# A change to a kernel

A Trainium2 kernel in raw Bass. Each change is traced through the code before it is run; then its result is given, and at the end why.

## The inputs

From the reference program:

~~~python
D_MODEL = 2048
BATCH = 1
SEQ = 1024
DEPTH = 1
DEC_BATCH = 8
DEC_SEQ = 4
PAST_LEN = 8192
PAGE_SIZE = 128
ML_H = 4
ML_W = D_MODEL // 2
ML_DH = ML_W // ML_H
SA_H = 4
SA_W = D_MODEL // 4
SA_DH = SA_W // SA_H
MEM_H = 4
MEM_W = D_MODEL // 4
MEM_DH = MEM_W // MEM_H
MIX_W = ML_W + SA_W + MEM_W
IDX_H = 8
IDX_D = 64
IDX_SCALE = (IDX_H * IDX_D) ** -0.5
TOPK_MAX = 256
N_MEM = 256
CHUNK = 64
Q_BLOCK = 128
ROPE_THETA = 10000.0
EPS = 1e-6
F32 = jnp.float32
IN_SPLITS = (
    ('ml_q', ML_W), ('ml_k', ML_W), ('ml_v', ML_W), ('ml_o', ML_W), ('ml_z', ML_W),
    ('ml_i', ML_H), ('ml_f', ML_H),
    ('sa_q', SA_W), ('sa_k', SA_W), ('sa_v', SA_W), ('sa_z', SA_W),
    ('idx_q', IDX_H * IDX_D), ('idx_k', IDX_D), ('idx_w', IDX_H),
    ('mem_q', MEM_W), ('mem_z', MEM_W),
)
IN_W = sum(w for _, w in IN_SPLITS)
kernel_name = 'hymba_mlstm_dsa_memory_decode_step'
_drawn_inputs = setup_inputs
def setup_inputs(seed: int = 0) -> dict:
    key = jax.random.key(seed)
    ks = jax.random.split(key, 24)
    n_pages = PAST_LEN // PAGE_SIZE
    n_used = DEC_BATCH * n_pages
    n_pool = n_used + (n_used + 3) // 4
    def nrm(k, shape, s=1.0):
        return s * jax.random.normal(k, shape, F32)
    page_table = jax.random.permutation(ks[10], n_pool)[:n_used].reshape(DEC_BATCH, n_pages).astype(jnp.int32)
    b_gates = jnp.concatenate([nrm(ks[14], (DEPTH, ML_H), 0.1), 3.0 + nrm(ks[15], (DEPTH, ML_H), 0.5)], axis=-1)
    return {
        'x_prompt': nrm(ks[0], (BATCH, SEQ, D_MODEL)),
        'x_sample': nrm(ks[1], (DEC_BATCH, DEC_SEQ, D_MODEL)),
        'state_mlstm_C': nrm(ks[2], (DEPTH, DEC_BATCH, ML_H, ML_DH, ML_DH), 0.05),
        'state_mlstm_n': nrm(ks[3], (DEPTH, DEC_BATCH, ML_H, ML_DH), 0.5),
        'state_mlstm_m': nrm(ks[4], (DEPTH, DEC_BATCH, ML_H)),
        'cache_k': nrm(ks[5], (DEPTH, n_pool, PAGE_SIZE, SA_H, SA_DH)),
        'cache_v': nrm(ks[6], (DEPTH, n_pool, PAGE_SIZE, SA_H, SA_DH)),
        'cache_kidx': nrm(ks[7], (DEPTH, n_pool, PAGE_SIZE, IDX_D)),
        'cache_mem_k': nrm(ks[8], (DEPTH, DEC_BATCH, N_MEM, MEM_H, MEM_DH)),
        'cache_mem_v': nrm(ks[9], (DEPTH, DEC_BATCH, N_MEM, MEM_H, MEM_DH)),
        'page_table': page_table,
        'mem_prompt': nrm(ks[11], (BATCH, N_MEM, D_MODEL)),
        'g_pre': 1.0 + nrm(ks[12], (DEPTH, D_MODEL), 0.05),
        'w_in': nrm(ks[13], (DEPTH, D_MODEL, IN_W), D_MODEL ** -0.5),
        'b_gates': b_gates,
        'g_head': 1.0 + nrm(ks[16], (DEPTH, ML_W), 0.05),
        'w_mem_k': nrm(ks[17], (DEPTH, D_MODEL, MEM_W), D_MODEL ** -0.5),
        'w_mem_v': nrm(ks[18], (DEPTH, D_MODEL, MEM_W), D_MODEL ** -0.5),
        'g_mem': 1.0 + nrm(ks[19], (DEPTH, D_MODEL), 0.05),
        'w_out': nrm(ks[20], (DEPTH, MIX_W, D_MODEL), MIX_W ** -0.5),
        'g_post': 1.0 + nrm(ks[21], (DEPTH, D_MODEL), 0.05),
    }
def setup_inputs(seed=0):
    import zlib
    import numpy as np
    out = dict(_drawn_inputs(seed))
    spreads = {}
    factors = {}
    for name, (base, spread) in spreads.items():
        noise = np.random.default_rng([zlib.crc32(name.encode()), seed]).standard_normal(out[name].shape)
        drawn = base * np.exp(spread * noise) if base else spread * noise
        out[name] = jnp.asarray(drawn.astype(out[name].dtype))
    for name, factor in factors.items():
        out[name] = (out[name] * factor).astype(out[name].dtype)
    return out
~~~

## The kernel

This version passes the check below. Parts that the changes do not touch are left out, as marked.

~~~python
import math
from contextlib import ExitStack
import numpy as np
import concourse.bass as bass
from concourse import mybir
F32 = mybir.dt.float32
I32 = mybir.dt.int32
U32 = mybir.dt.uint32
BF16 = mybir.dt.bfloat16
ALU = mybir.AluOpType
ACT = mybir.ActivationFunctionType
AX = mybir.AxisListType.X
P = 128
D = 2048
KT = D // P
SEQ = 1024
# ... lines 17 to 19 left out
QT = SEQ // P
# ... lines 21 to 26 left out
IDX_H, IDX_D = 8, 64
# ... lines 28 to 33 left out
C_Q, C_K, C_V, C_O, C_Z = (ML_W * j for j in range(5))
# ... lines 35 to 43 left out
T_Q, T_K, T_MQ, T_IQ, T_IK, T_SLOTS = 0, 4, 8, 12, 16, 17
NEG = -3.0e38
# ... lines 46 to 69 left out
class Program:
# ... lines 71 to 80 left out
    def run(self, stage):
        with ExitStack() as self.stage:
            self.in_stage = []
            stage(self)
            with self.nc.Block() as block:
                @block.sync
                def _(sp):
                    for s in self.in_stage:
                        sp.sem_clear(s)
    def sems(self, name, n):
        return [self.sem(f"{name}{j}") for j in range(n)]
    def sb(self, name, shape, dt=F32, at=None):
        return (at or self.outer).enter_context(self.nc.sbuf_tensor(name, shape, dt))
    def ps(self, name, shape, at, dt=F32):
        return at.enter_context(self.nc.psum_tensor(name, shape, dt))
    def scratch(self, name, shape, dt=F32):
        return self.nc.dram_tensor(name, shape, dt, kind="Internal").ap()
# ... lines 98 to 110 left out
class Gates:
    def __init__(self, k, st, wide):
        S = k.sem
# ... lines 114 to 119 left out
    def load(self, sp):
        k, ins, g_in = self.k, self.k.ins, self.loaded
        gi, gf, _, _, _, _, rst, isf = self.tables
        bg, m0, *_ = self.small
        for c, dst in ((C_I, gi), (C_F, gf)):
# ... lines 125 to 129 left out
    def store(self, sp):
        k, outs = self.k, self.k.outs
        gi, gf, lf, bb, mm, t1, _, _ = self.tables
# ... lines 133 to 140 left out
    def scalar(self, act, step):
        nc, g_abs, g_act = self.k.nc, self.steps, self.acted
        gi, _, lf, _, mm, t1, _, _ = self.tables
# ... lines 144 to 181 left out
        for (x, cs, n), (y, _, _) in zip(chunks(mm), chunks(bb)):
# ... lines 183 to 193 left out
        for (x, cs, n), (y, _, _), (z, _, _), (w, _, _) in zip(chunks(lf), chunks(bb), chunks(gi), chunks(gf)):
# ... lines 195 to 201 left out
class FirstProjection:
    MEM_K, MEM_V = -1, -2
    BLOCKS = [[(C_IQ, 288), (C_I, 8)], [(MEM_K, HW)], [(C_IQ + 288, 296)], [(MEM_V, HW)]]
# ... lines 205 to 217 left out
        at = 0
        for c0, n in self.BLOCKS[b]:
# ... lines 220 to 223 left out
    def quarter(self, w, j):
# ... lines 225 to 246 left out
def project_index(k):
    nc, ins, outs = k.nc, k.ins, k.outs
    S = k.sem
# ... lines 250 to 263 left out
    with ExitStack() as st:
        bank = [k.ps(f"bank{j}", [P, 512], st) for j in range(P_BANKS)]
# ... lines 266 to 269 left out
        area = k.area
# ... lines 271 to 289 left out
        at = 7 * TOK
# ... lines 291 to 322 left out
        def _(sp):
# ... lines 324 to 329 left out
            def load_first(part):
                s, dst = weights_of_piece(0, part)
                for c0, lo, hi in fp.pieces_of(0, 0, fp.WIDTH[0]):
                    sp.dma_start(dst[:, :, lo:hi], k.w_in_v[:, s, c0:c0 + hi - lo]).then_inc(w_first[part], 16)
            def load_w(b, part):
                c0, wd = fp.BLOCKS[b][0]
                s, dst = weights_of_piece(b, part)
# ... lines 337 to 342 left out
            def store(m):
# ... lines 344 to 346 left out
                c0 = fp.BLOCKS[b][0][0]
# ... lines 348 to 352 left out
                if t == QT:
                    for j in range(4):
                        lo, hi = fp.quarter(wd, j)
# ... lines 356 to 364 left out
            def load_r(n):
# ... lines 366 to 370 left out
                for dst, src in ((ix[0:r, u, :, :].rearrange("p h d -> p (h d)"), k.proj[rs, C_IQ:C_IW]),
                                 (cs2[0:r, u, :, :], ins["rot64"][rs, :, :])):
                    sp.dma_start(dst, src).then_inc(r_loaded[u], 16)
# ... lines 374 to 426 left out
        def _(pool):
# ... lines 428 to 435 left out
            for n in range(N_TILES):
                r0, r = fp.rows(n)
                who, dst = ("prompt", slice(r0, r0 + r)) if n < QT else ("sample", slice(0, NS))
                pool.wait_ge(ix_done, n + 1)
                nc.gpsimd.dma_start(outs[f"{who}_kidx"][dst, :], rix[0:r, IDX_H, :]).then_inc(kidx_stored, 16)
# ... lines 441 to 447 left out
        def _(dve):
# ... lines 449 to 483 left out
        def _(act):
# ... lines 485 to 497 left out
            def evacuate(m):
# ... lines 499 to 501 left out
                if fp.TILES[m][1] < QT:
                    nc.scalar.activation(pout[:, j, 0:wd], src[:, 0:wd], ACT.Copy).then_inc(copied, 1)
                else:
# ... lines 505 to 507 left out
                    nc.scalar.activation(pout[:, j, 0:last], src[:, 0:last], ACT.Copy).then_inc(copied, 1)
            def keep_group(n, g):
# ... lines 510 to 514 left out
                nc.scalar.activation(keep_at[0:m, s:s + wd, 0:r],
                                     rbank[g][0:m, 0:wd * P].rearrange("p (h q) -> p h q", q=P)[:, :, 0:r],
                                     ACT.Copy).then_inc(g_kept, 1)
# ... lines 518 to 521 left out
                act.dma_start(k.headT[:, T_IQ:T_IK, at_], keep_at[:, 0:4, 0:r]).then_inc(r_stored, 16)
                act.dma_start(k.headT[0:IDX_D, T_IK, at_], keep_at[0:IDX_D, 4, 0:r]).then_inc(r_stored, 16)
# ... lines 524 to 545 left out
        def _(pe):
# ... lines 547 to 568 left out
            def multiply(m, extra):
                b, t = fp.TILES[m]
                wd, dst, prior = width(m), bank_of(m), bank_before(m)
# ... lines 572 to 578 left out
                for c in range(KT):
# ... lines 580 to 587 left out
                    elif t == QT:
                        for j in range(4):
                            lo, hi = fp.quarter(wd, j)
# ... lines 591 to 613 left out
class Quads:
# ... lines 615 to 622 left out
        self.PLACES = [dict(zip(("X", "21", "12", "22"), (ring[(i - n) % 4] for i in range(4))), **{"11": 1})
                       for n in range(self.N)]
    def column(self, n):
        return self.ORDER[n][0]
    def function(self, n):
# ... lines 628 to 630 left out
    def shaped(self, n):
        return self.function(n) != ACT.Copy
    def shaped_before(self, n):
        return sum(self.shaped(i) for i in range(n))
    def uses(self, n, name):
        j = self.PLACES[n][name]
        return sum(self.PLACES[i][x] == j for i in range(n + 1) for x in ("11", "21", "12", "22"))
LIMITS_IN, MERGE_IN, START_IN, IDS_IN, ROTARY_IN, DOTS_IN = 4, 5, 7, 8, 9, 12
def select(k):
    nc, ins, outs = k.nc, k.ins, k.outs
    S = k.sem
    fq = Quads()
    const, small, pick_in = S("select_consts"), S("select_small"), S("pick_loaded")
    pages = k.pages
    pages_turned, kt_a, kt_v = S("pages_turned"), S("keysT_by_act"), S("keysT_by_dve")
    unit_turned, dotted, relu_s, summed = S("unit_turned"), S("unit_dotted"), S("unit_relu"), S("unit_summed")
    qz_ready, s_copied = S("qz_wz_ready"), S("decode_scores_copied")
    ki_in, q_in, q_free = S("kiT_loaded"), k.sems("qiT_loaded", 2), S("qiT_free")
    dots, relus, accs, biased = S("dots_ready"), S("relu_ready"), S("score_summed"), S("score_biased")
    order_sem = S("select_dve_order")
    causal_ready, sel_ready, (sel_out,) = S("causal_ready"), S("selection_ready"), k.queue_sems("selection_stored", 1)
    (causal_out,) = k.queue_sems("causal_stored", 1)
    counted, bias_set, limits_set, search_sem = k.sems("span_counted", 2), k.sems("search_bias_set", 2), S("limits_set"), S("search_order")
    cand_ready, starts_ready, list_ready, gc_ready = (
# ... lines 655 to 658 left out
    q_loaded, product, decoded = k.sems("quarter_loaded", 5), S("product_ready"), S("quad_decode_ready")
    first_read, sums_read, decode_read = S("first_products_read"), S("sums_read"), S("quad_decode_copied")
    w_sums, x_sums, shaped = S("weight_sums"), S("row_sums"), S("quad_shaped")
    quad_out, decode_out = k.sems("quad_stored", 4), S("quad_decode_stored")
    r_loaded, mq_in, sa_done, sa_ord = k.sems("rot_loaded", 2), S("dec_mq_loaded"), S("sa_rotated"), S("sa_rotary_order")
# ... lines 664 to 668 left out
    UNITS = 32
# ... lines 670 to 680 left out
    with ExitStack() as st:
        bank = [k.ps(f"sbank{j}", [P, 512], st) for j in range(8)]
        rbank = bank[5:7]
        pout = k.sb("pout_b", [P, 6, 512], at=st)
# ... lines 685 to 690 left out
        relu = flat[:, 0:2048].rearrange("p (m n) -> p m n", n=512)
# ... lines 692 to 695 left out
        kiT = pout[:, 4:6, :].rearrange("p a n -> p (a n)")
        qiT = spare[:, :].rearrange("p (u j n) -> p u j n", u=2, n=P)
        causal = spare[:, :].rearrange("p (t n) -> p t n", t=2)
# ... lines 699 to 703 left out
        iw = k.sb("iw", [P, 6, IDX_H], at=st)
        pick = k.sb("pick_sb", [P, 2, 8], at=st)
        nbias = k.sb("nbias", [P, DEC_T], at=st)
        kpos = k.sb("kpos_sb", [P, 512], at=st)
        qrel = k.sb("qrel_sb", [P, 2 * QT], at=st)
# ... lines 709 to 732 left out
        parts = (slice(0, 3), slice(3, 6))
# ... lines 734 to 738 left out
        cut = k.sb("cut", [P, 6], at=st)
        signs = [spare[:, 512 * j:512 * (j + 1)].bitcast(BF16) for j in range(2)]
        scratch, prefix = ss[:, 1024:2048], spare
# ... lines 742 to 747 stand in the diff
        rqk = f2[:, 0:1024].rearrange("p (h d) -> p h d", d=DH)
        ta = f2[:, 1024:2048].rearrange("p (a h d) -> p a h d", a=2, d=DH // 2)
        cs = spare[:, 512:768].rearrange("p (u a d) -> p u a d", u=2, a=2)
# ... lines 751 to 753 left out
        def items():
            for j in range(2):
                yield j, 2 + j, j, 0, (3 + j) * P
# ... lines 757 to 762 stand in the diff
            return range(3 * (n - ROTARY_IN), 3 * (n - ROTARY_IN) + 3) if 0 <= n - ROTARY_IN < 3 else ()
        def turned_before(n, phase):
            if phase in (3, 5) and rotated_in(n):
                return [rotated_in(n)[(phase - 3) // 2]]
            if phase == 1 and rotated_in(n - 1):
# ... lines 768 to 770 left out
        def _(sp):
            sp.dma_start(pick[:, :, :], ins["pick"].rearrange("p (s c) -> p s c", s=2)).then_inc(pick_in, 16)
            for s2 in range(2):
                half = slice(64 * s2, 64 * s2 + 64)
                for par in range(2):
                    sp.dma_start(qi4[half, par, :, :], k.headT[64 * par:64 * par + 64, T_IQ:T_IK, SEQ:TOK]
                                 ).then_inc(const, 16)
            sp.dma_start(ktn[0:64, :], k.headT[0:IDX_D, T_IK, SEQ:TOK]).then_inc(const, 16)
            for s2 in range(2):
                sp.dma_start(kiT[64 * s2:64 * s2 + 64, :], k.headT[0:IDX_D, T_IK, 0:SEQ]).then_inc(ki_in, 16)
            for name, dst in (("new_bias", nbias), ("qrel", qrel), ("slot0", slot0), ("cand_base", cbase)):
                sp.dma_start(dst[:], ins[name][:, :]).then_inc(small, 16)
            sp.dma_start(kpos[:], ins["kpos"][0:1, :].partition_broadcast(P)).then_inc(small, 16)
            sp.dma_start(new0[:], ins["new_ids"][0:1, 0:2 * NS].partition_broadcast(P)).then_inc(small, 16)
            sp.dma_start(iw[:, :, :], k.proj[2 * P:SEQ, C_IW:C_MQ].rearrange("(i p) h -> p i h", p=P)
                         ).then_inc(small, 16)
            for tile, u in ((2, 0), (3, 1)):
                sp.dma_start(qiT[:, u, :, :], k.headT[:, T_IQ:T_IK, tile * P:(tile + 1) * P]).then_inc(q_in[u], 16)
            def load_quarter(n, name):
                j = fq.PLACES[n][name]
                c, h = int(name[0]) - 1, int(name[1]) - 1
                c0 = fq.column(n) + 256 * h
                sp.dma_start(quarter[j], k.w_in_v[:, 8 * c:8 * c + 8, c0:c0 + 256]).then_inc(q_loaded[j], 16)
            load_quarter(0, "11")
            load_quarter(0, "21")
            sp.wait_ge(pages_turned, 3)
            load_quarter(0, "12")
            load_quarter(0, "22")
            for tile in range(4, QT):
                sp.wait_ge(q_free, tile - 3)
                sp.dma_start(qiT[:, tile % 2, :, :], k.headT[:, T_IQ:T_IK, tile * P:(tile + 1) * P]
                             ).then_inc(q_in[tile % 2], 16)
            def load_next(n, name):
                j = fq.PLACES[n][name]
                if n + 1 < NQ:
                    for x in ("11", "21", "12", "22"):
                        if fq.PLACES[n + 1][x] == j:
                            load_quarter(n + 1, x)
            def store_quad(n, kind, t):
                lower, right = kind in (1, 2), kind >= 2
                if kind == 0:
                    sp.wait_ge(first_read, 8 * n + 4 + t + 1)
                elif fq.shaped(n):
                    sp.wait_ge(shaped, 12 * fq.shaped_before(n) + 4 * (kind - 1) + t + 1)
                else:
                    sp.wait_ge(sums_read, 20 * n + 4 * (kind + 1) + t + 1)
                if fq.turned(n):
                    r0, j = 256 * (t % 2) + (SEQ // 2 if lower else 0), t // 2 + (2 if right else 0)
                    if fq.column(n) == C_MQ:
                        dst = k.headT[:, T_MQ + j, r0:r0 + 256]
                    else:
                        c0 = fq.column(n) - C_Q + P * j
                        dst = k.qT[c0:c0 + P, r0:r0 + 256]
                else:
                    r0, c0 = t * P + (SEQ // 2 if lower else 0), fq.column(n) + (256 if right else 0)
                    dst = k.proj[r0:r0 + P, c0:c0 + 256]
                sp.dma_start(dst, qout[:, t, :]).then_inc(quad_out[t], 16)
            def store_quad_decode(n):
                sp.wait_ge(decode_read, n + 1)
                c0 = fq.column(n)
# ... lines 831 to 833 left out
            def stored_by(n):
                for t in range(4):
                    sp.wait_ge(quad_out[t], 64 * n)
                sp.wait_ge(decode_out, 64 * n)
            def load_r(n):
# ... lines 839 to 842 left out
                for dst, src in ((qk[0:r, u, :, :].rearrange("p h d -> p (h d)"), k.proj[rs, C_SQ:C_SV]),
                                 (cs[0:r, u, :, :], ins["rot128"][rs, :, :])):
                    sp.dma_start(dst, src).then_inc(r_loaded[u], 16)
# ... lines 846 to 851 left out
            def quad(n):
# ... lines 853 to 857 left out
                sp.wait_ge(w_sums, 4 * n + 4)
                sp.wait_ge(product, 28 * n + 12)
# ... lines 860 to 865 left out
                sp.wait_ge(product, 28 * n + 16)
# ... lines 867 to 874 left out
                sp.wait_ge(product, 28 * n + 20)
# ... lines 876 to 879 left out
                sp.wait_ge(product, 28 * n + 24)
                load_next(n, "12")
                if n + 1 == NQ:
                    sp.wait_ge(r_stored, 16 * N_TILES)
                    sp.dma_start(k.kT, k.headT[:, T_K:T_K + H, 0:SEQ]).then_inc(k.keys_in, 16)
# ... lines 885 to 888 left out
                if n + 1 == NQ:
                    sp.wait_ge(product, 28 * n + 28)
# ... lines 891 to 915 left out
        def _(pool):
            pool.wait_ge(const, 16 * 5)
            for p in range(1, 4):
                if p >= 2:
                    pool.wait_ge(pages_turned, p - 1)
# ... lines 921 to 925 left out
                order(nc.gpsimd.memset(bits[:, j:j + 1], 1 << j))
            order(nc.gpsimd.memset(flip[:], -2147483648))
# ... lines 928 to 933 stand in the diff
            def settle(g, r):
                cs_ = parts[g]
                pool.wait_ge(counted[g], 3 * (r + 1))
                order.step(nc.gpsimd.tensor_tensor(over[:, cs_], count[:, cs_], least[:, cs_], ALU.subtract))
                if r == 0:
                    order.step(nc.gpsimd.tensor_scalar(level[:, cs_], over[:, cs_], 0.0, -2147483648.0, ALU.is_gt, ALU.mult))
                    order.step(nc.gpsimd.tensor_scalar(side[:, cs_], over[:, cs_], 0.0, 2.0, ALU.is_gt, ALU.mult))
                    order.step(nc.gpsimd.tensor_scalar(side[:, cs_], side[:, cs_], -1.0, None, ALU.add))
                else:
                    order.step(nc.gpsimd.tensor_tensor(over[:, cs_], over[:, cs_], side[:, cs_], ALU.mult))
                    order.step(nc.gpsimd.tensor_scalar(kept[:, cs_], over[:, cs_], 0.0, float(1 << (31 - r)), ALU.is_gt,
# ... lines 945 to 955 left out
            pool.wait_ge(causal_out, 16 * 2)
# ... lines 957 to 972 left out
            for n in range(N_TILES):
                r0, r = rows(n)
                who, dst = ("prompt", slice(r0, r0 + r)) if n < QT else ("sample", slice(0, NS))
# ... lines 976 to 996 left out
        def _(pe):
            def turn(n):
# ... lines 999 to 1001 left out
                if n:
                    pe.wait_ge(kt_a, n)
                for c in range(8):
                    if c == 4 and n:
                        pe.wait_ge(kt_v, n)
# ... lines 1007 to 1011 left out
                if n % 8 == 7:
                    pe.wait_ge(unit_turned, 2 * n + 2)
                    pe.sem_inc(pages_turned, 1)
            def dot(n):
                p = n // 8
                pe.wait_ge(kt_a, n + 1)
                pe.wait_ge(kt_v, n + 1)
# ... lines 1019 to 1022 left out
                for b2 in range(2):
                    half = slice(64 * b2, 64 * b2 + 64)
# ... lines 1025 to 1027 left out
            def total(n):
# ... lines 1029 to 1032 left out
                for h in range(2):
                    half = slice(64 * h, 64 * h + 64)
                    last = nc.tensor.matmul(bank[j][half, :], wz[:, 2 * p + h, half], relu[:, (n + h) % 4, :],
                                            start=p == 0, stop=p == 3)
                last.then_inc(summed, 1)
# ... lines 1038 to 1050 left out
            last.then_inc(dotted, 1)
            pe.wait_ge(relu_s, UNITS + 1)
            for p in range(4):
# ... lines 1054 to 1071 stand in the diff
            pe.wait_ge(relus, 84)
            at = None
            def quad_decode(n):
                for c in range(KT):
                    for j in range(4):
                        name = f"{1 + c // 8}{1 + j // 2}"
                        last = nc.tensor.matmul(bank[4][NS * j:NS * (j + 1), 0:P], k.xT[:, c, SEQ:TOK],
                                                at[name][:, c % 8, P * (j % 2):P * (j % 2 + 1)], start=c == 0,
                                                stop=c == KT - 1, skip_group_check=True)
                last.then_inc(decoded, 1)
# ... lines 1082 to 1094 left out
            def quad(n):
                nonlocal at
                at = {name: quarter[j] for name, j in fq.PLACES[n].items()}
                loaded = lambda name: pe.wait_ge(q_loaded[fq.PLACES[n][name]], 16 * fq.uses(n, name))
                upper, lower = 0, SEQ // 2
                of_x = lambda c0, r0: lambda c, a, b: k.xT[:, c0 + c, r0 + a:r0 + b]
                of = lambda x: lambda c, a, b: x[:, c, a:b]
                for phase, (x, name, first_) in enumerate((
                        (of_x(0, upper), "11", True), (of_x(8, upper), "21", False), (of(rows_b), "11", True),
                        (of_x(0, lower), "X", True), (of_x(8, lower), "21", False), (of(rows_a), "12", True),
# ... lines 1105 to 1110 stand in the diff
                        if phase == 0:
                            if opening:
                                loaded("11")
                            if n:
                                last_of = t | 1 if fq.turned(n - 1) else t
                                pe.wait_ge(sums_read, 20 * (n - 1) + 16 + last_of + 1)
                        if phase == 1:
                            if opening:
                                loaded("21")
                            pe.wait_ge(first_read, 8 * n + t + 1)
                        if phase == 2:
                            pe.wait_ge(first_read, 8 * n + 4 + t + 1)
                            if opening:
                                pe.wait_ge(w_sums, 4 * n + 2)
                                pe.wait_ge(x_sums, 2)
                        if phase >= 3:
                            pe.wait_ge(sums_read, 20 * n + 4 * (phase - 3) + t + 1)
                            if phase == 3 and opening:
                                pe.wait_ge(x_sums, 3)
                            if phase in (4, 5) and opening:
                                pe.wait_ge(w_sums, 4 * n + phase - 1)
                            if phase == 6 and opening:
                                pe.wait_ge(x_sums, 4)
                        if t == 3 and phase == 0:
# ... lines 1135 to 1138 left out
                            quad_decode(n)
                        for c in range(8):
                            if whole:
                                u = t // 2
                                last = nc.tensor.matmul(bank[2 * u][:, :], at[name][:, c, P * u:P * (u + 1)], x(c, 0, SEQ // 2),
                                                        start=first_ and c == 0, stop=c == 7, skip_group_check=True)
                            else:
# ... lines 1146 to 1151 stand in the diff
        def _(act):
            for n in range(UNITS):
                act.wait_ge(unit_turned, 2 * n + 1)
                if n >= 2:
                    act.wait_ge(dotted, n - 1)
                nc.scalar.activation(ktT[:, n % 2, 0:4, :].rearrange("p a b -> p (a b)"), bank[4][:, :],
                                     ACT.Copy).then_inc(kt_a, 1)
                if n:
                    act.wait_ge(dotted, n)
                    if n > 4:
                        act.wait_ge(summed, (n - 5) // 2 + 1)
                    nc.scalar.activation(relu[:, (n - 1) % 4, :], bank[6 + (n - 1) % 2][:, :],
                                         ACT.Relu).then_inc(relu_s, 1)
            n = UNITS
            act.wait_ge(dotted, n)
            act.wait_ge(summed, (n - 5) // 2 + 1)
            nc.scalar.activation(relu[:, (n - 1) % 4, :], bank[6 + (n - 1) % 2][:, :], ACT.Relu).then_inc(relu_s, 1)
            act.wait_ge(dotted, n + 1)
            nc.scalar.activation(rn[:], bank[6][:, 0:16], ACT.Relu).then_inc(relu_s, 1)
            act.wait_ge(summed, UNITS // 2)
            for m, tile, u, f, n in items():
# ... lines 1173 to 1182 stand in the diff
                    elif r or g:
                        act.wait_ge(counted[1 - g], 3 * (r + g - 1) + x + 2)
                    nc.scalar.activation(signs[j % 2][:, 0:widths[j]], spans[j], ACT.Sign,
                                         bias=bias[:, j:j + 1].bitcast(F32) if r else 0.0, scale=1.0,
                                         accum_out=count[:, j:j + 1]).then_inc(counted[g], 1)
            def tallies(n, at, number):
                for i in range(24 * n + at, min(24 * n + at + number, 64)):
                    tally(i % 2, i // 2)
            def keep_groups(q):
                r0, r = rows(q)
                place, at_ = 2 * q, slice(r0, r0 + r)
                if q:
                    act.wait_ge(r_stored, 16 * q)
                for g in range(3 if q == QT else 2):
                    act.wait_ge(g_turned, place + g + 1)
                    nc.scalar.activation(keep_at[:, 4 * g:4 * g + 4, 0:r],
                                         rbank[g % 2][:, :].rearrange("p (h q) -> p h q", q=P)[:, :, 0:r], ACT.Copy
                                         ).then_inc(g_kept, 1)
                top = T_IQ if q == QT else T_MQ
                act.wait_ge(g_kept, place + top // 4)
                act.dma_start(k.headT[:, 0:top, at_], keep_at[:, 0:top, 0:r]).then_inc(r_stored, 16)
            def quad(n):
# ... lines 1205 to 1226 stand in the diff
                        act.dma_start(k.sel[t * P:(t + 1) * P, 512 * f:512 * f + wd], chunk(m)[:, 0:wd]).then_inc(sel_out, 16)
                for q in turned_before(n, 3):
                    keep_groups(q)
                for kind in (2, 3, 4):
                    if kind == 3:
                        for q in turned_before(n, 5):
                            keep_groups(q)
                    for t in range(4) if fq.shaped(n) else ():
# ... lines 1235 to 1241 stand in the diff
        @block.vector
        def _(dve):
            order = Order(dve, order_sem)
            def keep_keys(n):
# ... lines 1246 to 1248 left out
                nc.vector.tensor_copy(ktT[:, n % 2, 4:8, :].rearrange("p a b -> p (a b)"),
                                      bank[5][:, :]).then_inc(kt_v, 1)
# ... lines 1251 to 1256 left out
            for p in range(4):
                for half in range(2):
                    for s2 in range(2):
                        c0 = 32 * (2 * half + s2) + 8 * p
# ... lines 1261 to 1264 left out
            for b in range(DEC_B):
                for s2 in range(2):
                    half = slice(64 * s2, 64 * s2 + 64)
                    c0 = 64 * (b % 2) + 32 * s2
# ... lines 1269 to 1276 left out
            dve.wait_ge(summed, UNITS // 2 + 1)
            dve.wait_ge(small, 16 * 7)
            for j in range(4):
                nc.vector.tensor_copy(ss[:, 512 * j:512 * (j + 1)], bank[j][:, :]).then_inc(s_copied, 1)
            nc.vector.tensor_tensor(ss[:, S_COLS - DEC_T:], bank[7][:, 0:4], nbias[:], ALU.add).then_inc(s_copied, 1)
            order(nc.vector.tensor_scalar(iw[:], iw[:], IDX_SCALE, None, ALU.mult))
            order(nc.vector.tensor_scalar(code[:], slot0[:], 4096.0, None, ALU.mult))
            dve.sem_inc(accs, 4)
            for m, tile, u, f, n in items():
                dst = chunk(m)[:, 0:n]
                nc.vector.tensor_scalar(dst, kpos[:, 0:n], qrel[:, 2 * tile + f:2 * tile + f + 1], NEG, ALU.is_gt,
                                        ALU.mult).then_inc(biased, 1)
                dve.wait_ge(biased, m + 1)
                for h in range(IDX_H):
# ... lines 1291 to 1302 stand in the diff
                elif what == 1:
                    order(nc.vector.tensor_copy(vals[:, 8 * i:8 * i + 8], m8s[:]))
                    order.step(nc.vector.max_index(c8s[:], m8s[:], ss[:]))
# ... lines 1306 to 1328 left out
            def mark(j):
# ... lines 1330 to 1335 left out
                nc.vector.tensor_scalar(spans[j], eq, -1.0, -NEG, ALU.add, ALU.mult).then_inc(sel_ready, 1)
# ... lines 1337 to 1372 left out
            def look_up(x, what):
                lo = slice(32 * x, 32 * x + 32)
# ... lines 1375 to 1406 left out
            def key_dots(n):
# ... lines 1408 to 1413 left out
                nc.vector.tensor_tensor(prod[:, n % 2, :], kg[:, c, :], qb[:, q, :], ALU.mult).then_inc(k_free, 1)
                dve.wait_ge(k_free, n + 1)
                nc.vector.tensor_reduce(k.sck[:, n % 2, 4 * (n // 2):4 * (n // 2) + 4],
# ... lines 1417 to 1422 stand in the diff
                if n == LIMITS_IN:
                    if s == 4:
# ... lines 1425 to 1447 left out
                if DOTS_IN <= n < DOTS_IN + 3 and s >= (12 if n == DOTS_IN else 4):
                    i = s - 12 if n == DOTS_IN else 16 + 24 * (n - DOTS_IN - 1) + s - 4
# ... lines 1450 to 1477 stand in the diff
                dve.wait_ge(w_sums, 4 * n + 2)
                dve.wait_ge(product, 28 * n + 8)
                weight_sum(at["21"], at["21"], at["11"], ALU.subtract)
                weight_sum(at["12"], at["22"], at["11"], ALU.subtract)
                for kind, (out, x) in enumerate(((part2, part2), (part3, part2), (qout, part2), (qout, part3), (qout, part2))):
                    for t in range(4):
                        dve.wait_ge(product, 28 * n + 4 * (kind + 2) + t + 1)
                        if kind == 1:
                            dve.wait_ge(sums_read, 20 * n + t + 1)
                        if kind >= 2:
                            dve.wait_ge(sums_read, 20 * n + 4 * (kind - 2 if kind == 3 else 0) + t + 1)
                            dve.wait_ge(quad_out[t], 16 * (4 * n + kind - 1))
                        nc.vector.tensor_tensor(out[:, t, :], x[:, t, :], product_at(n, t), ALU.add).then_inc(sums_read, 1)
# ... lines 1491 to 1498 left out
def attend_bc(k):
    nc, ins, outs = k.nc, k.ins, k.outs
    S = k.sem
# ... lines 1502 to 1507 left out
    mkd_late, dmq_in, dmq_set = k.sems("dec_memk_late", DEC_B - 5), S("dec_mq_loaded"), S("dec_mq_spread")
# ... lines 1509 to 1518 left out
    loaded = k.sems("tile_loaded", 2)
    w_in, y_out = k.sems("w_bc_loaded", O_B), k.sems("y_part_stored", 2)
# ... lines 1521 to 1530 left out
    with ExitStack() as st:
# ... lines 1532 to 1575 left out
        def _(sp):
            def load(t):
                rows, u = slice(t * P, (t + 1) * P), t % 2
                sp.dma_start(qT[:, u, :, :], k.headT[:, T_Q:T_Q + H, rows]).then_inc(loaded[u], 16)
                sp.dma_start(mq[:, u, :, :], k.headT[:, T_MQ:T_MQ + H, rows]).then_inc(loaded[u], 16)
# ... lines 1581 to 1583 left out
            sp.dma_start(dmq[:, :, :], k.headT[:, T_MQ:T_MQ + H, SEQ:TOK]).then_inc(dmq_in, 16)
# ... lines 1585 to 1657 left out
        def _(pool):
# ... lines 1659 to 1669 left out
        def _(pe):
# ... lines 1671 to 1851 left out
        def _(act):
# ... lines 1853 to 1924 left out
        def _(dve):
# ... lines 1926 to 2063 left out
UNITS = NCH * ML_H
# ... lines 2065 to 2069 left out
        at = [0]
# ... lines 2071 to 2082 left out
        at = slice(c * P, (c + 1) * P)
        sp.dma_start(self.q[:, r, :, :], k.qT[h * ML_D:(h + 1) * ML_D, at].rearrange("(c p) t -> p c t", p=P)
                     ).then_inc(self.loaded[r], 16)
        for dst, c0 in ((self.kk, C_K), (self.o, C_O), (self.z, C_Z)):
# ... lines 2087 to 2092 left out
def mix_out(k):
    nc, ins, outs = k.nc, k.ins, k.outs
    S = k.sem
# ... lines 2096 to 2131 left out
    with ExitStack() as st:
# ... lines 2133 to 2171 left out
        def _(sp):
# ... lines 2173 to 2247 left out
        def _(dve):
# ... lines 2249 to 2423 left out
        def _(act):
# ... lines 2425 to 2513 left out
        def _(pool):
# ... lines 2515 to 2601 left out
        def _(pe):
# ... lines 2603 to 2667 left out
            def decode(m):
# ... lines 2669 to 2677 left out
                if h == 0:
                    pe.wait_ge(q_slot, b + 1)
                    pe.wait_ge(d_col, m + ML_H)
                    for c in range(2):
                        for x in range(ML_H):
                            last = nc.tensor.matmul(dnum[NS * x:NS * (x + 1), 0:V1], dq1[:, b % 2, x, c, :],
                                                    ds[:, 4 * (b % 2) + x, c, :], start=False, stop=False,
                                                    skip_group_check=True)
# ... lines 2686 to 2768 left out
        k.headT = k.scratch("headT", [P, T_SLOTS, TOK])
# ... lines 2770 to 2786 left out
        k.area = k.sb("area", [P, 5 * D])
# ... lines 2788 to 2792 left out
                k.xT = k.sb("xT", [P, KT, TOK], at=xs)
# ... lines 2794 to 2871 left out
~~~

## The check

Each version is built for the chip and then run in the instruction-level simulator with its race detector on. The run must end, and the outputs must be finite and agree with the reference within bounds. A version can fail by a data race, a semaphore race, a deadlock, NaN or inf, wrong values, a read of memory that it has not written, or a refusal by the build. The simulator fills memory that was never written with NaN and refuses most reads of bytes that still belong to an earlier tile.

## Change 1, to the kernel above

~~~diff
--- before.py
+++ after.py
@@ -742,6 +742,7 @@
         eighth = lambda x: x.rearrange("p (c n) -> p c n", c=8)
         fourth = lambda x: x.rearrange("p a n -> p (a n)").rearrange("p (c n) -> p c n", c=4)
         quarter = [eighth(flat[:, at:at + 2048]) for at in (6144, 4096, 8192, 10240, 12288)]
+        relu_i = k.area[:, 4096:6144].rearrange("p (m n) -> p m n", n=512)
         rows_a, rows_b, rows_d = eighth(k.area[:, 0:4096]), eighth(flat[:, 0:4096]), eighth(k.area[:, 4096:8192])
         part2, part3, qout = (fourth(pout[:, 2 * j:2 * j + 2, :]) for j in range(3))
         qk = f1.rearrange("p (u h d) -> p u h d", u=2, d=DH)
@@ -757,6 +758,9 @@
             for tile in range(4, QT):
                 for f in range(2):
                     yield 2 * tile - 6 + f, tile, tile % 2, f, min((tile + 1) * P - 512 * f, 512)
+        EARLY = [m for m, _, _, _, n in items() if n >= 3 * P]
+        lo_, hi_ = slice(0, SEQ // 2), slice(SEQ // 2, SEQ)
+        a11, a12, a21, a22 = (k.xT[:, c:c + 8, r] for r in (lo_, hi_) for c in (0, 8))
         def product_at(n, t):
             return bank[t // 2 * 2][:, 256 * (t % 2):256 * (t % 2) + 256] if fq.turned(n) else bank[t][:, 0:256]
         def rotated_in(n):
@@ -928,6 +932,19 @@
             for j, n in enumerate(widths):
                 order(nc.gpsimd.memset(least[:, j:j + 1], 2.0 * TOPK - 1.5 - n))
             order.then()
+            pool.wait_ge(pages_turned, 4)
+            nc.gpsimd.tensor_tensor(rows_a, a21, a22, ALU.add).then_inc(x_sums, 1)
+            pool.wait_ge(summed, UNITS // 2 + 1)
+            pool.wait_ge(x_sums, 1)
+            nc.gpsimd.tensor_tensor(rows_b, rows_a, a11, ALU.subtract).then_inc(x_sums, 1)
+            at0 = fq.PLACES[0]
+            for name in ("12", "22"):
+                pool.wait_ge(q_loaded[at0[name]], 16)
+            pool.wait_ge(x_sums, 2)
+            nc.gpsimd.tensor_tensor(quarter[at0["X"]], quarter[at0["22"]], quarter[at0["12"]], ALU.subtract).then_inc(w_sums, 1)
+            pool.wait_ge(w_sums, 1)
+            nc.gpsimd.tensor_tensor(a21, a11, a21, ALU.subtract).then_inc(x_sums, 1)
+            pool.wait_ge(x_sums, 3)
             pool.wait_ge(causal_ready, 2)
             for t in range(2):
                 nc.gpsimd.dma_start(k.sel[t * P:(t + 1) * P, 0:512], causal[:, t, :]).then_inc(causal_out, 16)
@@ -1054,18 +1071,38 @@
                 last = nc.tensor.matmul(bank[7][:, 0:4], wz[:, 2 * p, :], rn[:, 4 * p:4 * p + 4],
                                         start=p == 0, stop=p == 3)
             last.then_inc(summed, 1)
+            def early(i):
+                at0 = fq.PLACES[0]
+                t, phase, half = i // 2 % 4, i // 8, i % 2
+                name, c0 = ("11", "21")[phase], 8 * phase
+                if i == 0:
+                    pe.wait_ge(s_copied, 5)
+                if t == 0 and half == 0:
+                    pe.wait_ge(q_loaded[at0[name]], 16)
+                if phase == 1 and half == 0:
+                    pe.wait_ge(first_read, t + 1)
+                for c in range(4 * half, 4 * half + 4):
+                    last = nc.tensor.matmul(bank[t][:, 0:256], k.xT[:, c0 + c, t * P:(t + 1) * P], quarter[at0[name]][:, c, :],
+                                            start=phase == 0 and c == 0, stop=c == 7, skip_group_check=True)
+                if half:
+                    last.then_inc(product, 1)
             pe.wait_ge(ki_in, 32)
-            pe.wait_ge(s_copied, 5)
+            pe.wait_ge(kt_a, UNITS)
+            pe.wait_ge(kt_v, UNITS)
             pe.sem_inc(relus, 4)
             for m, tile, u, f, n in items():
                 if f == 0:
                     pe.wait_ge(q_in[u], 16 * (tile // 2))
                 for h in range(IDX_H):
                     half = slice(64 * (h % 2), 64 * (h % 2) + 64)
+                    if m == 0 and h == 3:
+                        pe.wait_ge(s_copied, 5)
                     pe.wait_ge(relus, m * 8 + h + 1)
-                    last = nc.tensor.matmul(bank[h % 4][:, 0:n], qiT[half, u, h // 2, :],
+                    last = nc.tensor.matmul(bank[4 + h % 4][:, 0:n], qiT[half, u, h // 2, :],
                                             kiT[half, 512 * f:512 * f + n], start=True, stop=True)
                     last.then_inc(dots, 1)
+                    if m in EARLY and h % 4 == 3:
+                        early(2 * EARLY.index(m) + h // 4)
                 if f == 1 or tile < 4:
                     pe.wait_ge(dots, m * 8 + 8)
                     pe.sem_inc(q_free, 1)
@@ -1105,6 +1142,8 @@
                         (of(rows_d), "22", False))):
                     for q in turned_before(n, phase):
                         turn_groups(q)
+                    if n == 0 and phase < 2:
+                        continue
                     whole = fq.turned(n)
                     for t in (1, 3) if whole else range(4):
                         opening = t == 1 if whole else t == 0
@@ -1146,6 +1185,10 @@
                                 last = nc.tensor.matmul(bank[t][:, 0:256], x(c, t * P, (t + 1) * P), at[name][:, c, :],
                                                         start=first_ and c == 0, stop=c == 7, skip_group_check=True)
                         last.then_inc(product, 2 if whole else 1)
+            at = {name: quarter[j] for name, j in fq.PLACES[0].items()}
+            for name in ("12", "22"):
+                pe.wait_ge(q_loaded[fq.PLACES[0][name]], 16)
+            quad_decode(0)
             for n in range(NQ):
                 quad(n)
         @block.scalar
@@ -1173,10 +1216,16 @@
                 for h in range(IDX_H):
                     act.wait_ge(dots, m * 8 + h + 1)
                     act.wait_ge(accs, m * 8 + h + 1)
-                    nc.scalar.activation(relu[:, h % 4, 0:n], bank[h % 4][:, 0:n], ACT.Relu).then_inc(relus, 1)
+                    nc.scalar.activation(relu_i[:, h % 4, 0:n], bank[4 + h % 4][:, 0:n], ACT.Relu).then_inc(relus, 1)
+                if m in EARLY:
+                    kind, t = EARLY.index(m) // 4, EARLY.index(m) % 4
+                    act.wait_ge(product, 4 * kind + t + 1)
+                    nc.scalar.activation((part2, qout)[kind][:, t, :], product_at(0, t), ACT.Copy).then_inc(first_read, 1)
             def tally(g, r):
                 if r:
                     act.wait_ge(bias_set[g], r)
+                elif g == 0:
+                    act.wait_ge(causal_out, 16 * 2)
                 for x, j in enumerate(range(3 * g, 3 * g + 3)):
                     if x == 2:
                         act.wait_ge(counted[g], 3 * r + 1)
@@ -1205,22 +1254,24 @@
                 function = fq.function(n)
                 for kind, out in enumerate((part2, qout)):
                     for t in range(4):
-                        act.wait_ge(product, 28 * n + 4 * kind + t + 1)
-                        if kind == 0 and n:
-                            act.wait_ge(sums_read, 20 * (n - 1) + 16 + t + 1)
-                        if kind == 1:
-                            act.wait_ge(quad_out[t], 64 * n)
-                        nc.scalar.activation(out[:, t, :], product_at(n, t), function if kind else ACT.Copy
-                                             ).then_inc(first_read, 1)
+                        if n:
+                            act.wait_ge(product, 28 * n + 4 * kind + t + 1)
+                            if kind == 0:
+                                act.wait_ge(sums_read, 20 * (n - 1) + 16 + t + 1)
+                            else:
+                                act.wait_ge(quad_out[t], 64 * n)
+                            nc.scalar.activation(out[:, t, :], product_at(n, t), function if kind else ACT.Copy
+                                                 ).then_inc(first_read, 1)
                         if kind == 0 and t == 3:
                             act.wait_ge(decoded, n + 1)
                             act.wait_ge(decode_out, 64 * n)
                             nc.scalar.activation(pout_dec[:, :], bank[4][:, 0:P], function).then_inc(decode_read, 1)
-                        tallies(n, 4 * kind + t, 1)
+                        if n:
+                            tallies(n, 4 * kind + t, 1)
                     if kind == 0:
                         for q in turned_before(n, 1):
                             keep_groups(q)
-                tallies(n, 8, 16)
+                tallies(n, 8 if n else 0, 16 if n else 24)
                 if n == LIMITS_IN + 1:
                     for m, t, u, f, wd in items():
                         act.wait_ge(sel_ready, t - 1)
@@ -1235,7 +1286,6 @@
                         act.wait_ge(sums_read, 20 * n + 4 * kind + t + 1)
                         nc.scalar.activation(qout[:, t, :], qout[:, t, :], function).then_inc(shaped, 1)
             act.wait_ge(accs, 84)
-            act.wait_ge(causal_out, 16 * 2)
             for n in range(NQ):
                 quad(n)
             act.wait_ge(r_stored, 16 * N_TILES)
@@ -1291,12 +1341,13 @@
                     dve.wait_ge(relus, m * 8 + h + 5)
                     if h:
                         dve.wait_ge(accs, m * 8 + h + 4)
-                    nc.vector.scalar_tensor_tensor(dst, relu[:, h % 4, 0:n], iw[:, tile - 2, h:h + 1], dst, ALU.mult,
+                    nc.vector.scalar_tensor_tensor(dst, relu_i[:, h % 4, 0:n], iw[:, tile - 2, h:h + 1], dst, ALU.mult,
                                                    ALU.add).then_inc(accs, 1)
             dve.wait_ge(accs, 84)
-            for t in range(2):
-                nc.vector.tensor_scalar(causal[:, t, :], kpos[:], qrel[:, 2 * t:2 * t + 1], NEG, ALU.is_gt,
-                                        ALU.mult).then_inc(causal_ready, 1)
+            def causal_tiles():
+                for t in range(2):
+                    nc.vector.tensor_scalar(causal[:, t, :], kpos[:], qrel[:, 2 * t:2 * t + 1], NEG, ALU.is_gt,
+                                            ALU.mult).then_inc(causal_ready, 1)
             def candidates(i, what):
                 if what == 0:
                     order.step(nc.vector.max(m8s[:], ss[:]))
@@ -1417,6 +1468,10 @@
                                         prod[:, n % 2, :].rearrange("p (h d) -> p h d", h=H), AX, ALU.add
                                         ).then_inc(dots_s, 1)
             def choosing(n, s):
+                if n == 0 and s == 4:
+                    causal_tiles()
+                if n == 0 and s == 11:
+                    last_row_sum()
                 if n < LIMITS_IN and s >= 4:
                     i = 24 * n + s - 4
                     candidates(i // 3, i % 3)
@@ -1450,28 +1505,21 @@
                     key_dots(i)
             def weight_sum(out, x, y, op):
                 nc.vector.tensor_tensor(quarter[out], quarter[x], quarter[y], op).then_inc(w_sums, 1)
-            def row_sums():
-                lo, hi = slice(0, SEQ // 2), slice(SEQ // 2, SEQ)
-                a11, a12, a21, a22 = (k.xT[:, c:c + 8, r] for r in (lo, hi) for c in (0, 8))
-                dve.wait_ge(pages_turned, 4)
-                nc.vector.tensor_tensor(rows_a, a21, a22, ALU.add).then_inc(x_sums, 1)
-                dve.wait_ge(x_sums, 1)
-                nc.vector.tensor_tensor(rows_b, rows_a, a11, ALU.subtract).then_inc(x_sums, 1)
-                nc.vector.tensor_tensor(a21, a11, a21, ALU.subtract).then_inc(x_sums, 1)
-                dve.wait_ge(x_sums, 2)
+            def last_row_sum():
+                dve.wait_ge(x_sums, 3)
                 nc.vector.tensor_tensor(rows_d, a12, rows_b, ALU.subtract).then_inc(x_sums, 1)
             def quad(n):
                 at = fq.PLACES[n]
-                dve.wait_ge(product, 28 * n)
-                for name in ("12", "22"):
-                    dve.wait_ge(q_loaded[at[name]], 16 * fq.uses(n, name))
-                weight_sum(at["X"], at["22"], at["12"], ALU.subtract)
-                if n == 0:
-                    row_sums()
+                if n:
+                    dve.wait_ge(product, 28 * n)
+                    for name in ("12", "22"):
+                        dve.wait_ge(q_loaded[at[name]], 16 * fq.uses(n, name))
+                    weight_sum(at["X"], at["22"], at["12"], ALU.subtract)
                 for s in range(4):
                     choosing(n, s)
                 dve.wait_ge(w_sums, 4 * n + 1)
                 dve.wait_ge(product, 28 * n + 4)
+                dve.wait_ge(decoded, n + 1)
                 weight_sum(at["11"], at["X"], at["11"], ALU.add)
                 for s in range(4, 8):
                     choosing(n, s)
~~~

### Trace

1. The diff, in order:
 - Names: `relu_i` = `k.area[:, 4096:6144]`; `EARLY`; the `a11`..`a22` slices of `k.xT`.
 - Pool: gains the row sums (`x_sums` 1 to 3) and the first X weight sum (`w_sums` 1).
 - PE: `early(i)` puts quad 0, phases 0 and 1, into banks 0 to 3. The index dots move to banks 4 to 7. `quad_decode(0)` is called ahead of the quads.
 - PE `quad`: phases 0 and 1 are skipped for n = 0.
 - ACT: relus go to `relu_i`. Copies into `part2` and `qout` happen inside the items loop, counted on `first_read`. The `causal_out` wait moves into `tally`.
 - ACT `quad(0)`: its copies are dropped and the tallies regrouped.
 - DVE: reads `relu_i`; `causal_tiles` moves to n = 0, s = 4; `last_row_sum` moves to s = 11; a `decoded` wait is added; the first X sum is removed.

2. Item table. `items()` yields m = 0 with n = 384 and m = 1 with 512, then f = 0, 1 pairs: tile 4 gives m = 2 (512), m = 3 (128); tile 5 gives m = 4 (512), m = 5 (256); tile 6 gives m = 6 (512), m = 7 (384); tile 7 gives m = 8 (512), m = 9 (512). There are 10 items and 80 relus, and 80 + 4 agrees with `relus, 84`. `EARLY` = [0, 1, 2, 4, 6, 7, 8, 9], which is eight items giving i = 0..15. Product reaches 8, the same as phases 0 and 1 gave before. The count closes.

3. Can the early handshake deadlock? At m = 0, h = 3, PE issues the dot, then `early(0)`, which waits `s_copied` 5, already required by `if m == 0 and h == 3`. Those copies depend on `summed`, issued earlier by PE. At m = 6, phase 1, t = 0 waits `first_read` 1, posted by ACT after item 0 on product 1. At m = 9, t = 3 waits `first_read` 4, posted after m = 4. ACT waits product only after its eight relus, whose dots PE issues before `early` half 1. No cycle appears.

4. Are the new dot banks free? Banks 4 and 5 were read by the transposes' copies, and `kt_a, UNITS` and `kt_v, UNITS` cover them. Bank 6 is last read by the `rn` activation, covered by `relu_s, UNITS + 1`. Bank 7 holds the new sums that DVE copies as the fifth `s_copied`, and its first dot is h = 3, after the wait. Banks 0 to 3 hold scores until `s_copied` 5, waited at i = 0. `quad_decode(0)` writes bank 4 after relus 84. This closes.

5. Does Pool disturb xT under `early`? The comprehension gives a11 = (lo, chunks 0:8), a12 = (lo, 8:16), a21 = (hi, 0:8), a22 = (hi, 8:16). Early reads rows 0 to 511 only. Pool rewrites a21, rows 512 to 1023, after `x_sums` 2, when both earlier readers are complete. Phase 3 waits `x_sums` 3. The written range is disjoint from the early reads.

6. Who holds `relu_i`? ACT writes it, and DVE reads it under `relus` and frees it under `accs`. `rows_d` overlaps it and is written by DVE after `accs, 84`. `rows_b` is flat[0:4096]; Pool waits `summed` 17, by which time PE has read the old `relu` at flat[0:2048]. The owner of flat[2048:4096] and the ring order behind X are in left-out lines, so nothing is claimed there.

7. Are the early copies' destinations free while items still run? The write is `nc.scalar.activation((part2, qout)[kind][:, t, :], ...)`. `qout` is `fourth(pout[:, 4:6, :])`: 1024 floats in four pieces of 256. The dots' moving operand is `kiT = pout[:, 4:6, :].rearrange("p a n -> p (a n)")`. These are the same bytes, so `qout[:, t, :]` is kiT columns 256t to 256t + 255.

8. The kind 1 writes, by hand. EARLY index 4 is m = 6: t = 0, columns 0:256. Index 5 is m = 7: t = 1, columns 256:512. Index 6 is m = 8: t = 2, columns 512:768. Index 7 is m = 9: t = 3, columns 768:1024. Later reads: m = 7 reads 512:896, m = 8 reads 0:512, m = 9 reads 512:1024. So the keys for m = 8 and m = 9 are destroyed before or during their use.

9. Is there at least an order? After m = 7, ACT's write of 256:512 waits `product` 6, posted by the second half of PE's early after dot h = 7. PE then goes straight to m = 8: h = 0 waits `relus` 65, h = 1 waits 66, h = 2 waits 67, h = 3 waits 68. Value 68 is 4 + 64, all relus through m = 7, issued before the copy into `qout`. None of these waits covers that copy, whose only increment is `first_read` 6. PE's next `first_read` wait is in `early` at m = 8, h = 3, t = 2, for value 3, already passed. The h = 0..3 dots of m = 8 therefore read kiT[0:512] on PE while ACT writes 256:512, unordered.

10. The same holds at m = 8 and m = 9: `qout` t = 2 against kiT[512:1024], dots h = 0 to 3. The m = 6 write to columns 0:256 is different. The h = 0 dot of m = 8 waits relus 65, posted by an ACT instruction after that write on a strict FIFO queue (the Trainium skill on PSUM, "Engine vs sequencer instructions"). That pair is ordered, but it feeds projection products in as keys, giving wrong scores for tile 7. Was this protected before? Previously the `qout` write sat in ACT's `quad(0)` after `accs, 84`, past all dots.

11. Remaining places. `quad_decode(0)` now runs ahead of quad 0, and DVE's new `decoded` wait stands before the overwrite of "11", so its weights are intact. `causal_out` 32 is waited at the first tally, before `signs` rewrites `spare`. DVE issues `causal_tiles` at s = 4 of quad 0; reaching it needs product 4 and `decoded` 1, both met without ACT tallies, so no cycle appears.

12. Weighing: the `qout`/`kiT` overlap is met on every schedule. It contains unordered read/write pairs between ACT and PE at m = 7 to 8 and m = 8 to 9, which a race detector should report before outputs are compared. Wrong values from the ordered overwrite rank second. The forecast is a data race in SBUF.

Verdict before the run: it fails with a data race (chance of passing: 4 in 100).

### Result

The version failed with a data race.

~~~text
RaceCondition: Single-core race (core 0)
WRITE(pout_b) without proper synchronization with prior op READ(pout_b) which is PE instruction #1148, but this WRITE is only synchronized with PE instructions through #1145.
Prior Instruction I-4245 :  PE Matmult wait:S[relu_ready]>=67 out=[dt.float32@sbank6_set:[[512, 128], [1, 512]]] in=[dt.float32@pout_b_set+2048:[[3072, 64], [1, 512]], dt.float32@spare_set+640:[[1024, 64], [1, 128]]] start_tensor_calc=True stop_tensor_calc=True tile_size=(64, 128) tile_position=(0, 0)  update:S[dots_ready]++1
Current Instruction I-9584 : ACT Activation wait:S[product_ready]>=6 out=[dt.float32@pout_b_set+2304:[[3072, 128], [1, 256]]] in=[dt.float32@sbank1_set:[[512, 128], [1, 256]], 0, 1, 0] func=ActivationFunctionType.Copy  update:S[first_products_read]++1
~~~

## Trying a fix

Step 9 found this: the Activation write at `pout_b`+2304 is `qout` t = 1 on `product_ready` 6; the Matmult read is `kiT[0:512]` on `relu_ready` 67. Kind 1 copies must follow every dot; banks 0 to 3 can hold them until ACT's `quad(0)`.

~~~diff
--- before.py
+++ after.py
@@ -1218,8 +1218,8 @@
                     act.wait_ge(accs, m * 8 + h + 1)
                     nc.scalar.activation(relu_i[:, h % 4, 0:n], bank[4 + h % 4][:, 0:n], ACT.Relu).then_inc(relus, 1)
-                if m in EARLY:
-                    kind, t = EARLY.index(m) // 4, EARLY.index(m) % 4
-                    act.wait_ge(product, 4 * kind + t + 1)
-                    nc.scalar.activation((part2, qout)[kind][:, t, :], product_at(0, t), ACT.Copy).then_inc(first_read, 1)
+                if m in EARLY[:4]:
+                    t = EARLY.index(m)
+                    act.wait_ge(product, t + 1)
+                    nc.scalar.activation(part2[:, t, :], product_at(0, t), ACT.Copy).then_inc(first_read, 1)
             def tally(g, r):
                 if r:
@@ -1255,5 +1255,5 @@
                 for kind, out in enumerate((part2, qout)):
                     for t in range(4):
-                        if n:
+                        if n or kind:
                             act.wait_ge(product, 28 * n + 4 * kind + t + 1)
                             if kind == 0:
~~~

ACT reaches `quad(0)` after `dots` 80 and `accs` 84, so no read of `kiT` remains. The four early and four later copies still make `first_read` 8; early phase 1 needs only 4, and `quad_decode(0)` needs none, so no cycle appears. Phase 2 still waits 5 to 8 before reusing the banks. The remaining risk is a hidden overlap in left-out lines, chiefly at X or `part2`; passing is likely. Chance of passing: 80 in 100.

The patched version passed the check.

The run confirms that the two hunks together cure the fault; it was not run on a chip, and neither hunk was tried alone. All of the early matmuls stay; what is given up is the overlap of the four kind 1 copies with the items loop. The second hunk also gives those four copies `fq.function(0)` again, where change 1 had `ACT.Copy`; the lines that set that function are left out, so whether the values differed there is not shown. "must follow every dot" is too strict: the copies for t = 0 and 1 need only follow the dots of m = 8, which read their columns last.

## Why change 1 failed

The rule, that a write needs an ordering with another engine's prior read of the bytes it overlaps, comes from the message; that `qout` and `kiT` overlap comes from the code. Before the change these copies sat in ACT's `quad(0)` after `act.wait_ge(accs, 84)`, past every dot.

A chip would be harmed (not run): the h = 4 dot of m = 8 waits 69, a relu issued after the copy, so on in-order ACT it reads projection products as keys.

The trace in hindsight. The forecast was right, and steps 7 to 9 decided it; the reported pair is among those named in step 9. Step 6 left the owner of flat[2048:4096] and the ring order open because lines are left out. The patched version keeps those Pool sums and passes the simulator, which closes that doubt for the check only. In step 5, "both earlier readers" miscounts: of the two earlier Pool row sums only the one into `rows_a` reads `a21`, while the one into `rows_b` reads `rows_a` and `a11`; the ordering concluded there still holds. The second fault, the ordered overwrite in step 10, is absent from the patched version, since no copy into `qout` is issued before ACT has passed `accs` 84.

To carry over. When a write is moved ahead of work that used to finish first, resolve its destination to the underlying tensor and columns, and compare them with every operand that the remaining work still reads or writes. Then check both the ordering and whether the old bytes are still needed.
